# A change to a kernel

A Trainium2 kernel in raw Bass. Each change is traced through the code before it is run; then its result is given, and at the end why.

## The inputs

From the reference program:

~~~python
D_MODEL = 1024
BATCH = 1
SEQ = 256
DEPTH = 2
HEAD_DIM = 64
FOX_HEADS = 6
DIL_KV_HEADS = 4
DIL_PATTERNS = ((128, 1), (512, 4), (2048, 16))
DIL_Q_HEADS = DIL_KV_HEADS * len(DIL_PATTERNS)
MOBA_HEADS = 6
MOBA_BLOCK = 256
MOBA_TOPK = 3
Q_BLOCK = 128
ROPE_THETA = 500000.0
ROPE_DIM = HEAD_DIM // 4
N_BRANCH = 3
D_FF = -(-(8 * D_MODEL) // (3 * 256)) * 256
LN_EPS = 1e-5
DN_ALPHA = (2 * DEPTH) ** 0.25
DN_BETA = (8 * DEPTH) ** -0.25
IN_SIZES = (FOX_HEADS * HEAD_DIM, FOX_HEADS * HEAD_DIM, FOX_HEADS * HEAD_DIM, FOX_HEADS,
            DIL_Q_HEADS * HEAD_DIM, DIL_KV_HEADS * HEAD_DIM, DIL_KV_HEADS * HEAD_DIM,
            MOBA_HEADS * HEAD_DIM, MOBA_HEADS * HEAD_DIM, MOBA_HEADS * HEAD_DIM,
            N_BRANCH * D_MODEL)
D_IN = sum(IN_SIZES)
kernel_name = 'hybrid_fox_dilated_moba_deepnorm'
_drawn_inputs = setup_inputs
def setup_inputs(seed: int = 0) -> dict:
    key = jax.random.key(seed)
    ks = jax.random.split(key, 20)
    f32 = jnp.float32
    in_scales = (1.0, 1.0, DN_BETA, 0.1, 1.0, 1.0, DN_BETA, 1.0, 1.0, DN_BETA, 1.0)
    col_scale = jnp.concatenate([jnp.full((n,), sc, f32) for n, sc in zip(IN_SIZES, in_scales)])
    wa = FOX_HEADS * HEAD_DIM
    wb = DIL_KV_HEADS * HEAD_DIM
    wc = MOBA_HEADS * HEAD_DIM
    nrm = lambda k, shp: jax.random.normal(k, shp, f32)
    return {
        'x': nrm(ks[0], (BATCH, SEQ, D_MODEL)),
        'ln_in_g': 1.0 + 0.02 * nrm(ks[1], (D_MODEL,)),
        'ln_in_b': 0.02 * nrm(ks[2], (D_MODEL,)),
        'w_in': nrm(ks[3], (DEPTH, D_MODEL, D_IN)) * D_MODEL ** -0.5 * col_scale,
        'b_f': jax.random.uniform(ks[4], (DEPTH, FOX_HEADS), f32, 2.0, 6.0),
        'w_pa': nrm(ks[5], (DEPTH, wa, D_MODEL)) * wa ** -0.5,
        'w_pb': nrm(ks[6], (DEPTH, wb, D_MODEL)) * wb ** -0.5,
        'w_pc': nrm(ks[7], (DEPTH, wc, D_MODEL)) * wc ** -0.5,
        'w_o': nrm(ks[8], (DEPTH, D_MODEL, D_MODEL)) * D_MODEL ** -0.5 * DN_BETA,
        'ln1_g': 1.0 + 0.02 * nrm(ks[9], (DEPTH, D_MODEL)),
        'ln1_b': 0.02 * nrm(ks[10], (DEPTH, D_MODEL)),
        'w_gate': nrm(ks[11], (DEPTH, D_MODEL, D_FF)) * D_MODEL ** -0.5,
        'w_up': nrm(ks[12], (DEPTH, D_MODEL, D_FF)) * D_MODEL ** -0.5,
        'w_down': nrm(ks[13], (DEPTH, D_FF, D_MODEL)) * D_FF ** -0.5 * DN_BETA,
        'ln2_g': 1.0 + 0.02 * nrm(ks[14], (DEPTH, D_MODEL)),
        'ln2_b': 0.02 * nrm(ks[15], (DEPTH, D_MODEL)),
    }
def setup_inputs(seed=0):
    import zlib
    import numpy as np
    out = dict(_drawn_inputs(seed))
    spreads = {}
    factors = {'b_f': 32.824}
    for name, (base, spread) in spreads.items():
        noise = np.random.default_rng([zlib.crc32(name.encode()), seed]).standard_normal(out[name].shape)
        drawn = base * np.exp(spread * noise) if base else spread * noise
        out[name] = __import__('jax').numpy.asarray(drawn.astype(out[name].dtype))
    for name, factor in factors.items():
        out[name] = (out[name] * factor).astype(out[name].dtype)
    return out
~~~

## The kernel

This version passes the check below. Parts that the changes do not touch are left out, as marked.

~~~python
import math
from contextlib import ExitStack
import concourse.bass as bass
from concourse import mybir
F32 = mybir.dt.float32
F32R = mybir.dt.float32r
I32 = mybir.dt.int32
ALU = mybir.AluOpType
ACT = mybir.ActivationFunctionType
P = 128
D_MODEL, SEQ, DEPTH = 1024, 256, 2
HEAD_DIM, ROPE_HALF = 64, 8
ROPE_THETA = 500000.0
FOX_HEADS, DIL_KV_HEADS, MOBA_HEADS = 6, 4, 6
DIL_PATTERNS = ((128, 1), (512, 4), (2048, 16))
GROUPS = len(DIL_PATTERNS)
D_FF = 2816
LN_EPS = 1e-5
ALPHA = (2 * DEPTH) ** 0.25
SCALE = HEAD_DIM ** -0.5
TT = SEQ // P
KT = D_MODEL // P
NW = 512
D_IN = 6662
GATE0 = D_IN - 3 * D_MODEL
BIG = 1e30
TOP = 3e38
QKV = [
# ... lines 29 to 32 left out
    (1670, 512, [("qk", 1, 4, 512)]),
    (2182, 512, [("v", 1, 0, 256), ("qk", 2, 0, 256)]),
    (2694, 512, [("qk", 2, 2, 512)]),
    (3206, 384, [("v", 2, 0, 384)]),
]
BRANCH_KT = [3, 2, 3]
BRANCH_HEADS = [FOX_HEADS, DIL_KV_HEADS, MOBA_HEADS]
K_PAIR = [3, 6, 3]
HI_SLOTS, RAW_SLOTS = 5, 3
PAIRS = [h // 2 for h in BRANCH_HEADS]
ACT_SLOTS = [[0, 1, 2, 3], [4, 5, 6, 7]]
Y_SLOTS = [[0, 1, 2], [3, 4], [5, 0, 1]]
HELD = 3
WARM = (10, 3)
QUARTERS = 4
STAGES = 2
FFN_CHUNKS = D_FF // 256
TURNED = 2
def layer_pieces(layer, w):
    def rows(m, k0, nk, c0, width):
        return m[layer, k0 * P:(k0 + nk) * P, c0:c0 + width].rearrange("(k p) n -> p k n", p=P)
    out = {}
    order = []
    def piece(name, transfers, nk, cols):
        out[name] = (transfers, nk, cols)
        order.append(name)
    for c, (c0, width, _) in enumerate(QKV):
        if layer == 0 and c == 0:
            continue
        for half in range(2):
            piece(("qkv", c, half), [(rows(w["w_in"], 4 * half, 4, c0, width), 0, width)], 4, width)
    for b, name in enumerate(("w_pa", "w_pb", "w_pc")):
        for n in range(2):
            for half in range(2):
                c0 = GATE0 + b * D_MODEL + n * NW
                piece(("gate", b, n, half), [(rows(w["w_in"], 4 * half, 4, c0, NW), 0, NW)], 4, NW)
        for n in range(2):
            piece(("proj", b, n), [(rows(w[name], 0, BRANCH_KT[b], n * NW, NW), 0, NW)], BRANCH_KT[b], NW)
    for half in range(2):
        for n in range(2):
            piece(("wo", half, n), [(rows(w["w_o"], 4 * half, 4, n * NW, NW), 0, NW)], 4, NW)
    def gate_up(c):
        for half in range(2):
            piece(("gu", c, half), [(rows(w["w_gate"], 4 * half, 4, c * 256, 256), 0, 256),
                                    (rows(w["w_up"], 4 * half, 4, c * 256, 256), 256, 256)], 4, NW)
    def down(c):
        piece(("down", c), [(rows(w["w_down"], 2 * c, 2, 0, D_MODEL), 0, D_MODEL)], 2, D_MODEL)
    gate_up(0)
    gate_up(1)
    down(0)
    for c in range(2, FFN_CHUNKS):
        gate_up(c)
        if c < FFN_CHUNKS - HELD + 1:
            down(c - 1)
    for c in range(FFN_CHUNKS - HELD, FFN_CHUNKS):
        down(c)
    return order, out
class Counts:
    def __init__(self):
        self.n = {}
    def next(self, key):
        self.n[key] = self.n.get(key, 0) + 1
        return self.n[key]
def write_plan(orders, base):
# ... lines 97 to 99 left out
    def bank(b):
        return b, count.next(("bank", b))
    spare = [7, 6]
    dense = [0]
    def aux_bank():
        spare.append(spare.pop(0))
        return bank(spare[-1])
    def dense_bank():
        dense[0] += 1
        return bank(dense[0] % 3)
    def turn(src, buf, k0, nk, t, dst, dst_k0, ready):
        use = aux_bank()
        plan.append(("turn", src, buf, k0, nk, t, dst, dst_k0, use, ready, count.next("turn")))
        return use
# ... lines 114 to 116 left out
    def split_hi():
        i = split_next[0]
        if i < total:
            plan.append(("hi", i, release.get(i - HI_SLOTS)))
            lo_waiting.append(i)
            split_next[0] += 1
    freed = [0]
    def split_lo():
        finish_lo()
        if lo_waiting:
            plan.append(("lo", lo_waiting.pop(0), (0, 1)))
    half_split = []
    def start_lo():
        finish_lo()
        if lo_waiting:
            half_split.append(lo_waiting.pop(0))
            plan.append(("lo", half_split[0], (0,)))
    def finish_lo():
        if half_split:
            plan.append(("lo", half_split.pop(), (1,)))
# ... lines 137 to 139 left out
    def free_hi():
        if freed[0]:
            freed[0] -= 1
            split_hi()
    ahead = [True]
    weigh_next = [lambda: False]
    def prepare(i):
        if half_split and half_split[0] <= i:
            finish_lo()
        while lo_waiting and lo_waiting[0] <= i:
            split_lo()
        if attending[0]:
            start_lo()
        elif ahead[0]:
            split_lo()
        if not hi_held[0] and not weigh_next[0]():
            free_hi()
    def mm(i, t, lhs, outs, frees, lhs_ready, full=()):
        prepare(i)
        plan.append(("mm", i, t, lhs, outs, frees and not full, lhs_ready, full))
        if frees:
            release[i] = ("filled", full[-1]) if full else ("used", count.next("used"))
            freed[0] += 1
    norm = [0]
    def statistics(srcs, times):
        plan.append(("statistics", list(srcs.items()), times, norm[0] // TT))
    def scale(t, *halves):
        if 0 in halves:
            norm[0] += 1
            norm_n[t] = norm[0]
        for nh in halves:
            plan.append(("scale", t, norm[0], nh))
    def split_to(i):
        if half_split and half_split[0] <= i:
            finish_lo()
        while lo_waiting and lo_waiting[0] <= i:
            split_lo()
    A, B, C, D, E, F = 1, 3, 4, 3, 2, 2
    def second_norm(blocks, piece0):
        if blocks == A:
            scale(1, 0)
            split_to(piece0 + D)
            scale(1, 1)
        ahead[0] = blocks > D
        if blocks == B:
            turn_x(1, 0)
        if blocks == C:
            turn_x(1, 1)
    turned = {}
    norm_n = {}
    def turn_x(t, *halves):
        for j in halves:
            turned[t, j] = turn("x", 0, 4 * j, 4, t, "act", 4 * j,
                                ("x", 2 * (norm_n[t] - 1) + j + 1))
    def turn_rows(t, *parts):
        for k0, nk in parts:
            use = aux_bank()
            turned.update({("first", t, k): use for k in range(k0, k0 + nk)})
            plan.append(("turn_rows", t, k0, nk, use))
    def split_rows(t):
        plan.append(("split_rows", t))
        turned[t, 0] = turned[t, 1] = ("rows", t + 1)
# ... lines 202 to 212 left out
    for layer, order in enumerate(orders):
        at = {name: base[layer] + n for n, name in enumerate(order)}
# ... lines 215 to 218 left out
        def weigh(d):
            d["weigh_n"] = count.next("weigh")
            plan.append(("weigh", d))
# ... lines 222 to 250 left out
        def half_tick():
            k = tick_at[0] - 1
            if 0 <= k - 1 < len(units) and stage_of[k - 1]["b"] == 1:
                weigh(stage_of[k - 1])
                free_hi()
            if 0 <= k < len(units) and stage_of[k]["s2"] is not None:
                plan.append(("late_exp", stage_of[k]))
            if k - 2 == PAIRS[0] * TT - 1:
                value_products(k - 2)
        def value_products(k):
            if 0 <= k < len(units) and stage_of[k]["t"] == TT - 1 and "o" not in stage_of[k]:
                d = stage_of[k]
                d["o"] = aux_bank()
                plan.append(("values", d, g0 + d["b"], count.next("values")))
                for t in range(TT):
                    y_turned[d["b"], t] = d["o"]
# ... lines 267 to 270 left out
        def dilated_next():
            k = tick_at[0] - 1
            return mid[0] and 0 <= k - 1 < len(units) and stage_of[k - 1]["b"] == 1
        weigh_next[0] = dilated_next
        def attend(ticks):
            attending[0] = ticks and (mid[0] or tick_at[0] < len(units) + 3)
            if ticks and mid[0]:
                half_tick()
                mid[0] = False
            elif ticks and tick_at[0] < len(units) + 3:
                tick()
                mid[0] = True
            finish_lo()
        def flush():
            for entry in list(later):
                entry[0] -= 1
                if entry[0] == 0:
                    later.remove(entry)
                    entry[1]()
        def qkv_done(c, t, use):
# ... lines 291 to 301 left out
            if ev is not None:
# ... lines 303 to 306 left out
                def turn_qk(ev=ev):
                    ev["bank"] = aux_bank()
                    qk_last[ev["b"]] = ev["bank"]
                    plan.append(("turn_qk", ev))
                later.append([2 if c > 2 else 1, turn_qk])
        def qkv(c, t, halves, use, frees, tick_too):
            for half in halves:
                mm(at[("qkv", c, half)], t, ("act", ACT_SLOTS[half]),
# ... lines 315 to 330 left out
            def first_mm(t, quarter, use):
                plan.append(("first_mm", t, quarter, use, turned["first", t, 2 * quarter]))
# ... lines 333 to 387 left out
        def gates(b):
            for n in range(2):
                use = [dense_bank() for t in range(TT)]
                for half in range(2):
                    for t in range(TT):
                        mm(at[("gate", b, n, half)], t, ("act", ACT_SLOTS[half]), [(use[t], 0, NW, half == 0, half == 1)],
                           t == TT - 1, turned[t, half], (use[t],) if half else ())
                        if half:
                            plan.append(("gate", n, t, use[t], merged_done.get((n, t)) if b == 2 else None))
                        attend(True)
                        flush()
        def turn_merged(n, t):
            turned["m", n, t] = turn("merged", 0, 4 * n, 4, t, "act", 4 * n, ("merge", merged_done[n, t]))
# ... lines 401 to 435 left out
        def gu_bank():
            gu_use[0] += 1
            return bank(4 + gu_use[0] % 2)
        def gate_up(c, t, half, use, frees):
            mm(at[("gu", c, half)], t, ("act", ACT_SLOTS[half]), [(use, 0, NW, half == 0, half == 1)],
               frees, turned[t, half], (use,) if half else ())
            if half:
                hid[c, t] = use
                plan.append(("hidden", c, t, use, count.next("hid")))
        def gate_up_turned(c, j, half, use):
            i = at[("gu", c, half)]
            prepare(i)
            plan.append(("mm_turned", i, j, half, use, [turned[t, half] for t in range(TT)]))
            if j:
                release[i] = ("filled", use[1]) if half else ("used", count.next("used"))
                freed[0] += 1
            if half:
                plan.append(("hidden_turned", c, j, use, count.next("hid"), count.next("hid_turned")))
                for t in range(TT):
                    turned["h", c, t] = ("hid_lo_done", count.n["hid_turned"])
        def turn_hid(c, t):
            if c >= TURNED:
                return
            turned["h", c, t] = turn("hid", c % 2, 0, 2, t, "y", 2 * (c % 3), ("bank", hid[c, t]))
        down_use = {t: None for t in range(TT)}
        def down(c, t, frees):
            if c == 0:
                down_use[t] = [bank(2 * n + t) for n in range(2)]
            last = c == FFN_CHUNKS - 1
            mm(at[("down", c)], t, ("y", [2 * (c % 3), 2 * (c % 3) + 1]),
               [(down_use[t][n], n * NW, NW, c == 0, last) for n in range(2)],
               frees, turned["h", c, t], tuple(down_use[t]) if last else ())
# ... lines 468 to 506 left out
TABLE_COLS = P + SEQ + GROUPS * SEQ + 2 * TT * ROPE_HALF
def norm_params(d, j):
    if j == 0:
        return d["ln_in_g"], d["ln_in_b"]
    layer, second = (j - 1) // 2, (j - 1) % 2
    name = "ln2" if second else "ln1"
    return d[name + "_g"][layer], d[name + "_b"][layer]
def trunk(nc, d):
    orders, pieces, base = [], [], []
    for layer in range(DEPTH):
        order, table = layer_pieces(layer, d)
        base.append(len(pieces))
        orders.append(order)
        pieces += [table[name] for name in order]
    PLAN = write_plan(orders, base)
    with ExitStack() as ctx:
        def sb(name, shape, dtype=F32):
            return ctx.enter_context(nc.sbuf_tensor(name, shape, dtype))
        def sem(name):
            return ctx.enter_context(nc.semaphore(name))
        bank = [ctx.enter_context(nc.psum_tensor(f"bank{b}", [P, 512], F32)) for b in range(8)]
        raw = [sb(f"raw{s}", [P, 2048]) for s in range(RAW_SLOTS)]
        w_hi = [sb(f"w_hi{s}", [P, 2048], F32R) for s in range(HI_SLOTS)]
        w_lo = [sb(f"w_lo{s}", [P, 2048], F32R) for s in range(HI_SLOTS)]
        x = [sb(f"x{t}", [P, D_MODEL]) for t in range(TT)]
        act_parts = sb("act_parts", [P, KT, 2, SEQ], F32R)
        hi = {"act": act_parts[:, :, 0, :], "y": sb("y_hi", [P, 6, SEQ], F32R)}
        lo = {"act": act_parts[:, :, 1, :], "y": sb("y_lo", [P, 6, SEQ], F32R)}
        values = [sb(f"values{s}", [P, TT, 384]) for s in range(2)]
        qk_hi = [sb(f"qk_hi{s}", [P, 8, SEQ], F32R) for s in range(2)]
# ... lines 537 to 541 left out
        prob = [[both_probs[t][:, e, :] for e in range(2)] for t in range(TT)]
        gain_bias = shared[:, 0:2 * D_MODEL].rearrange("p (a n) -> p a n", a=2)
        prob_t_squares = sb("prob_t_squares", [P, D_MODEL])
        prob_t = prob_t_squares[:, 0:6 * P].rearrange("p (a n) -> p a n", a=3)
        squares_out = prob_t_squares[:, :]
        act_fns = sb("act_fns", [P, 2048])
        act_fn = [act_fns[:, s * 512:(s + 1) * 512] for s in range(4)]
        first_raw = [(shared, act_fns)[q // 2][:, (q % 2) * 1024:(q % 2 + 1) * 1024].rearrange("p (k n) -> p k n", k=2)
                     for q in range(QUARTERS)]
        merged = [sb(f"merged{t}", [P, D_MODEL]) for t in range(TT)]
        tables = sb("tables", [P, TABLE_COLS])
        cum_row = sb("cum_row", [P, SEQ], F32R)
        pick = sb("pick", [P, FOX_HEADS], F32R)
        neg_max = sb("neg_max", [P, 8])
        denom = sb("denom", [P, 8])
        rdenom = sb("rdenom", [P, 8])
        f_bias = sb("f_bias", [P, DEPTH, FOX_HEADS])
        f_in = sb("f_in", [P, TT, FOX_HEADS])
        f_neg_abs = sb("f_neg_abs", [P, TT, FOX_HEADS])
        f_exp = sb("f_exp", [P, TT, FOX_HEADS])
        neg_logf = sb("neg_logf", [P, TT, FOX_HEADS])
        logf_hi = sb("logf_hi", [P, TT, P], F32R)
        logf_lo = sb("logf_lo", [P, TT, P], F32R)
        upper_r = sb("upper_r", [P, SEQ], F32R)
        rope_cos = sb("rope_cos", [P, 8, 2, ROPE_HALF])
        rope_sin = sb("rope_sin", [P, 8, 2, ROPE_HALF])
        stats = sb("stats", [P, TT, 2, 6])
        mean_var = sb("mean_var", [P, TT, 2])
        var_eps = sb("var_eps", [P, TT])
        half_var = sb("half_var", [P, TT])
        rstd = sb("rstd", [P, TT])
        newton = sb("newton", [P, TT])
        row_sum = sb("row_sum", [P, TT, 2])
        neg_mean = sb("neg_mean", [P, TT])
        square_sum = sb("square_sum", [P, TT])
        exponent = sb("exponent", [P, 1])
        col = 0
        def table(width):
            nonlocal col
            col += width
            return tables[:, col - width:col]
        ident = table(P)
        upper, pick_table = squares_out[:, 0:SEQ], squares_out[:, SEQ:SEQ + FOX_HEADS]
        norm_rows = squares_out[0:4, 288:288 + NW + 4]
        rows_hi, rows_lo = w_hi[HI_SLOTS - 1][:, 0:NW], w_lo[HI_SLOTS - 1][:, 0:NW]
        row_pick = w_hi[HI_SLOTS - 1][:, NW:NW + 4]
        causal = table(SEQ)
        dil_mask = table(GROUPS * SEQ).rearrange("p (g k) -> p g k", g=GROUPS)
# ... lines 590 to 600 left out
        filled = [sem(f"filled{b}") for b in range(8)]
        drained = [sem(f"drained{b}") for b in range(8)]
        hi_done = sem("hi_done")
        lo_done = sem("lo_done")
        piece_used = sem("piece_used")
        turn_hi = sem("turn_hi")
        roped = sem("roped")
        first_masked = sem("first_masked")
        exp_done = sem("exp_done")
        summed = sem("summed")
        silu_done = sem("silu_done")
        hid_done = sem("hid_done")
        hid_hi_done = sem("hid_hi_done")
        hid_lo_done = sem("hid_lo_done")
        merge_done = sem("merge_done")
        x_ready = sem("x_ready")
        mean_ready = sem("mean_ready")
        inverse_done = sem("inverse_done")
        weighed = sem("weighed")
        y_hi_done = sem("y_hi_done")
        squares_ready = sem("squares_ready")
        root_ready = sem("root_ready")
        x_loaded = [[sem(f"x_loaded{t}_{nh}") for nh in range(2)] for t in range(TT)]
        gb_loaded = sem("gb_loaded")
        ident_loaded = sem("ident_loaded")
        norms_loaded = sem("norms_loaded")
        tables_loaded = sem("tables_loaded")
        neg_abs_ready = sem("neg_abs_ready")
        log_ready = sem("log_ready")
        logf_ready = sem("logf_ready")
        logf_hi_done = sem("logf_hi_done")
        logf_lo_done = sem("logf_lo_done")
        logf_zeroed = sem("logf_zeroed")
        qk_hi_done = sem("qk_hi_done")
        cum_hi_done = sem("cum_hi_done")
        act_own = sem("act_own")
        dve_own = sem("dve_own")
        pool_own = sem("pool_own")
        out_done = sem("out_done")
        def slot_of(i, n_slots):
            return i % n_slots
        raw_count, so_far = [], [0] * RAW_SLOTS
        for i, (transfers, _, _) in enumerate(pieces):
            so_far[slot_of(i, RAW_SLOTS)] += 16 * len(transfers)
            raw_count.append((raw_full[slot_of(i, RAW_SLOTS)], so_far[slot_of(i, RAW_SLOTS)]))
        def weights(ring, i, n_rows):
            _, nk, cols = pieces[i]
            return ring[slot_of(i, n_rows)][:, 0:nk * cols]
        def wait_lo(engine, i):
            engine.wait_ge(lo_done, 2 * (i + 1))
        def source(src, buf, k, t):
            if src == "x":
                return x[t][:, k * P:(k + 1) * P]
            if src == "merged":
                return merged[t][:, k * P:(k + 1) * P]
            return act_fn[2 * buf + t][:, 256 + k * P:256 + (k + 1) * P]
        def group_view(ap, groups, width):
            return ap[:, 0:groups * width].rearrange("p (g k) -> p g k", g=groups)
        first_turns = [[step[4] for step in PLAN if step[0] == "turn_rows" and step[1] == t] for t in range(TT)]
        block = ctx.enter_context(nc.Block())
        @block.sync
        def _(sp):
            def load_gain_bias(j):
                g, b = norm_params(d, j)
                if j % 2:
                    b_pt, n_pt = last_probs
                    sp.wait_ge(filled[b_pt], n_pt)
                else:
                    sp.wait_ge(x_ready, 2 * TT * j)
                sp.dma_start(gain_bias[:, 0, :], g.partition_broadcast(P)).then_inc(gb_loaded, 16)
                sp.dma_start(gain_bias[:, 1, :], b.partition_broadcast(P)).then_inc(gb_loaded, 16)
            last_probs = None
            def load_x(t):
                for nh in range(2):
                    half = slice(nh * NW, (nh + 1) * NW)
                    sp.dma_start(x[t][:, half], d["x"][t * P:(t + 1) * P, half]).then_inc(x_loaded[t][nh], 16)
            def load_first(q):
                src = d["w_in"][0, 2 * q * P:2 * (q + 1) * P, 0:NW].rearrange("(k p) n -> p k n", p=P)
                sp.dma_start(first_raw[q], src).then_inc(first_loaded[q], 16)
# ... lines 680 to 687 left out
            norms, put_off = TT, None
            for step in PLAN:
                if step[0] == "hi":
                    i = step[1]
                    transfers, nk, cols = pieces[i]
                    if i == RAW_SLOTS:
                        sp.dma_start(tables[:, P:], d["tables"][:, P:TABLE_COLS]).then_inc(tables_loaded, 16)
# ... lines 695 to 700 left out
                    if i >= RAW_SLOTS:
                        wait_lo(sp, i - RAW_SLOTS)
                    dst = weights(raw, i, RAW_SLOTS).rearrange("p (k n) -> p k n", k=nk)
                    for src, c0, width in transfers:
                        sp.dma_start(dst[:, :, c0:c0 + width], src).then_inc(raw_count[i][0], 16)
                    if put_off is not None:
                        put_off -= 1
                        if put_off == 0:
                            load_gain_bias(norms // TT)
                            put_off = None
                elif step[0] == "scale" and step[3]:
                    norms += 1
                    if norms % TT == 0 and (norms // TT) % 2 == 0 and norms // TT <= 2 * DEPTH:
                        put_off = RAW_SLOTS
                elif step[0] == "turn_p" and step[1]["last"]:
                    last_probs = step[1]["pt"]
                    put_off = RAW_SLOTS
            for t in range(TT):
                for nh in range(2):
                    sp.wait_ge(x_ready, 2 * (TT * 2 * DEPTH + t) + nh + 1)
                    sp.dma_start(d["out"][t * P:(t + 1) * P, nh * NW:(nh + 1) * NW],
                                 x[t][:, nh * NW:(nh + 1) * NW]).then_inc(out_done, 16)
            sp.wait_ge(out_done, 16 * TT * 2)
        @block.gpsimd
        def _(pool):
            own = 0
            def link(ins):
                nonlocal own
                own += 1
                ins.then_inc(pool_own, 1)
                pool.wait_ge(pool_own, own)
            for part in (logf_hi, logf_lo):
                pool.memset(part[:, :, :].bitcast(F32), 0.0).then_inc(logf_zeroed, 1)
            link(pool.memset(exponent[:, :], -0.5))
            squares = 0
            tables_known = False
            for step in PLAN:
                if step[0] in ("spread", "sum") and not tables_known:
                    pool.wait_ge(tables_loaded, 48)
                    tables_known = True
                if step[0] == "spread" and step[6] is not None and step[6]["rope"]:
                    ev = step[6]
                    b, n = ev["use"]
                    heads = 2 * ev["np"]
                    t = ev["t"]
                    v = stage[ev["e"] % STAGES][:, 0:heads * HEAD_DIM].rearrange(
                        "p (h d) -> p h d", d=HEAD_DIM)[:, :, 0:2 * ROPE_HALF].rearrange(
                        "p h (a i) -> p h a i", a=2)
                    c4 = cos[:, t, :].unsqueeze(1).unsqueeze(1).broadcast_to([P, heads, 2, ROPE_HALF])
                    s4 = sin[:, t, :].unsqueeze(1).unsqueeze(1).broadcast_to([P, heads, 2, ROPE_HALF])
                    rc, rs = rope_cos[:, 0:heads], rope_sin[:, 0:heads]
                    pool.wait_ge(drained[b], n)
                    link(pool.tensor_tensor(rc, v, c4, ALU.mult))
                    link(pool.tensor_tensor(rs, v, s4, ALU.mult))
                    link(pool.tensor_tensor(v[:, :, 0, :], rc[:, :, 0, :], rs[:, :, 1, :], ALU.subtract))
                    pool.tensor_tensor(v[:, :, 1, :], rc[:, :, 1, :], rs[:, :, 0, :], ALU.add).then_inc(roped, 1)
                    pool.wait_ge(roped, ev["rope_n"])
                elif step[0] == "first_norm":
                    t = step[1]
                    pool.wait_ge(first_var, t + 1)
                    pool.tensor_tensor(rstd[:, t:t + 1], var_eps[:, t:t + 1], exponent[:, :],
                                       ALU.pow).then_inc(first_root, 1)
                elif step[0] == "statistics":
                    for t, _ in step[1]:
                        squares += 1
                        pool.wait_ge(squares_ready, squares)
                        link(pool.tensor_scalar(var_eps[:, t:t + 1], square_sum[:, t:t + 1], 1.0 / D_MODEL,
                                                step[2] * step[2] * LN_EPS, ALU.mult, ALU.add))
                        pool.tensor_tensor(rstd[:, t:t + 1], var_eps[:, t:t + 1], exponent[:, :],
                                           ALU.pow).then_inc(root_ready, 1)
                elif step[0] == "sum":
                    u = step[1]
                    w, pr = u["w"], both_probs[u["t"]]
                    pool.wait_ge(exp_done, 2 * u["u"] + 2)
                    link(pool.tensor_tensor(pr[:, :, 0:w], pr[:, :, 0:w], pr[:, :, w:2 * w], ALU.add))
                    pool.tensor_tensor(pr[:, :, 0:w], pr[:, :, 0:w], pr[:, :, 2 * w:3 * w],
                                       ALU.add).then_inc(summed, 1)
        @block.scalar
        def _(act):
            own = 0
            def link(ins):
                nonlocal own
                own += 1
                ins.then_inc(act_own, 1)
                act.wait_ge(act_own, own)
            means = 0
            for step in PLAN:
                kind = step[0]
                if kind == "hi":
                    i = step[1]
                    act.wait_ge(*raw_count[i])
                    if i >= HI_SLOTS:
                        how, r = step[2]
                        if how == "filled":
                            act.wait_ge(filled[r[0]], r[1])
                        else:
                            act.wait_ge(piece_used, r)
                    act.copy(weights(w_hi, i, HI_SLOTS), weights(raw, i, RAW_SLOTS)).then_inc(hi_done, 1)
                elif kind == "turn":
                    _, src, buf, k0, nk, t, dst, dk, (b, n), _, idx = step
                    act.wait_ge(filled[b], n)
                    act.copy(hi[dst][:, dk:dk + nk, t * P:(t + 1) * P],
                             group_view(bank[b], nk, P)).then_inc(turn_hi, 1)
                elif kind == "spread":
                    _, layer, c, t, (b, n), segs, ev, last_values = step
                    act.wait_ge(filled[b], n)
                    if last_values is not None:
                        act.wait_ge(filled[last_values[0]], last_values[1])
                    for s, (what, br, first, col0, width) in enumerate(segs):
                        src = bank[b][:, col0:col0 + width]
                        if what == "qk":
                            if ev["prev"] is not None:
                                pb_, pn = ev["prev"]["bank"]
                                act.wait_ge(filled[pb_], pn)
                            out = stage[ev["e"] % STAGES][:, 0:width]
                        elif what == "v":
                            out = values[(3 * layer + br) % 2][:, t, first:first + width]
                        else:
                            out = f_in[:, t, :]
# ... lines 820 to 831 left out
                elif kind == "forget":
                    _, layer, _ = step
                    act.wait_ge(neg_abs_ready, layer + 1)
                    link(act.activation(f_exp[:, :, :], f_neg_abs[:, :, :], ACT.Exp))
                    act.activation(f_exp[:, :, :], f_exp[:, :, :], ACT.Ln, bias=1.0).then_inc(log_ready, 1)
                    if layer == 0:
                        act.wait_ge(tables_loaded, 48)
# ... lines 839 to 845 left out
                elif kind == "scores" and not (step[1]["b"] == 1 and step[1]["t"]) or kind == "late_exp":
                    u = step[1]
                    for e, (b, n) in enumerate(u["s2"] or u["s"]):
# ... lines 849 to 852 left out
                        else:
                            act.wait_ge(drained[b], n)
                        act.activation(pr, pr, ACT.Exp, bias=neg_max[:, slot:slot + 1], scale=-1.0,
                                       accum_out=denom[:, slot:slot + 1]).then_inc(exp_done, 1)
                elif kind == "turn_p":
                    u = step[1]
                    b, n = u["pt"]
                    act.wait_ge(filled[b], n)
                    if u["values_of"] is not None:
                        vb, vn = u["values_of"]["o"]
                        act.wait_ge(filled[vb], vn)
                    t = u["t"]
                    act.copy(prob_t[:, t:2 * t + 1, :], group_view(bank[b], t + 1, 2 * P)).then_inc(drained[b], 1)
                elif kind == "weigh":
# ... lines 867 to 870 left out
                    for e in range(2):
                        slot = 2 * (u["u"] % 4) + e
                        pr = prob[u["t"]][e][:, 0:u["w"]]
                        ins = act.activation(pr, pr, ACT.Identity, scale=rdenom[:, slot:slot + 1])
                    ins.then_inc(weighed, 1)
                elif kind == "values":
                    _, u, _, _ = step
                    b, n = u["o"]
                    act.wait_ge(filled[b], n)
                    act.copy(hi["y"][:, Y_SLOTS[u["b"]][u["p"]], :], bank[b][:, 0:SEQ]).then_inc(y_hi_done, 1)
                elif kind == "gate":
                    _, nh, t, (b, n), last_merge = step
                    act.wait_ge(filled[b], n)
                    if last_merge is not None:
                        act.wait_ge(merge_done, last_merge)
                    act.activation(act_fn[2 * nh + t][:, :], bank[b][:, :], ACT.Tanh, scale=0.5).then_inc(drained[b], 1)
                elif kind == "turn_rows":
                    _, t, k0, nk, (b, n) = step
                    act.wait_ge(filled[b], n)
                    act.copy(merged[t][:, k0 * P:(k0 + nk) * P], bank[b][:, 0:nk * P]).then_inc(drained[b], 1)
                elif kind == "split_rows":
                    t = step[1]
                    for b, n in first_turns[t]:
                        act.wait_ge(drained[b], n)
                    act.copy(hi["act"][:, :, t * P:(t + 1) * P], group_view(merged[t], KT, P)).then_inc(first_hi, 1)
                elif kind == "statistics":
                    for t, _ in step[1]:
                        means += 1
                        act.wait_ge(mean_ready, means)
                        act.activation(squares_out, x[t][:, :], ACT.Square, bias=neg_mean[:, t:t + 1],
                                       accum_out=square_sum[:, t:t + 1]).then_inc(squares_ready, 1)
                elif kind == "hidden":
                    _, c, t, (b, n), _ = step
                    act.wait_ge(filled[b], n)
                    act.activation(act_fn[2 * (c % 2) + t][:, 0:256], bank[b][:, 0:256],
                                   ACT.Silu).then_inc(silu_done, 1)
                elif kind == "hidden_turned":
                    _, c, j, (gate, _), _, turned_n = step
                    a = act_fn[2 * (c % 2) + j]
                    act.wait_ge(drained[gate[0]], gate[1])
                    act.activation(a[:, 0:256], a[:, 0:256], ACT.Silu).then_inc(silu_done, 1)
                    act.wait_ge(hid_done, turned_n)
                    act.copy(hi["y"][:, 2 * (c % 3) + j, :], a[:, 256:512]).then_inc(hid_hi_done, 1)
        @block.vector
        def _(dve):
            own = 0
            def mark(ins):
                nonlocal own
                own += 1
                ins.then_inc(dve_own, 1)
            def settle():
                dve.wait_ge(dve_own, own)
            means = 0
            def link(ins):
                mark(ins)
                settle()
            for step in PLAN:
                kind = step[0]
                if kind == "lo":
                    i, parts = step[1], step[2]
                    half = pieces[i][1] * pieces[i][2] // 2
                    cols = slice(parts[0] * half, (parts[-1] + 1) * half)
                    dve.wait_ge(hi_done, i + 1)
                    dve.tensor_tensor(weights(w_lo, i, HI_SLOTS)[:, cols], weights(raw, i, RAW_SLOTS)[:, cols],
                                      weights(w_hi, i, HI_SLOTS)[:, cols].bitcast(F32),
                                      ALU.subtract).then_inc(lo_done, len(parts))
                elif kind == "turn":
                    _, src, buf, k0, nk, t, dst, dk, (b, n), _, idx = step
                    dve.wait_ge(turn_hi, idx)
                    full = group_view(bank[b], nk, P)
                    dve.tensor_tensor(lo[dst][:, dk:dk + nk, t * P:(t + 1) * P], full,
                                      hi[dst][:, dk:dk + nk, t * P:(t + 1) * P].bitcast(F32),
                                      ALU.subtract).then_inc(drained[b], 1)
                elif kind == "turn_qk":
                    ev = step[1]
                    b, n = ev["bank"]
                    pairs, cols = slice(ev["pair"], ev["pair"] + ev["np"]), slice(ev["t"] * P, (ev["t"] + 1) * P)
                    dve.wait_ge(qk_hi_done, ev["e"])
                    dve.tensor_tensor(qk_lo[ev["g"] % 2][:, pairs, cols], group_view(bank[b], ev["np"], P),
                                      qk_hi[ev["g"] % 2][:, pairs, cols].bitcast(F32),
                                      ALU.subtract).then_inc(drained[b], 1)
                elif kind == "forget":
                    _, layer, (fb, fn) = step
                    dve.wait_ge(tables_loaded, 48)
                    dve.wait_ge(drained[fb], fn)
                    link(dve.tensor_tensor(f_in[:, :, :], f_in[:, :, :],
                                           f_bias[:, layer, :].unsqueeze(1).broadcast_to([P, TT, FOX_HEADS]),
                                           ALU.add))
                    dve.scalar_tensor_tensor(out=f_neg_abs[:, :, :], in0=f_in[:, :, :], scalar=-1.0, in1=f_in[:, :, :],
                                             op0=ALU.mult, op1=ALU.min).then_inc(neg_abs_ready, 1)
                    dve.wait_ge(log_ready, layer + 1)
                    link(dve.scalar_tensor_tensor(out=neg_logf[:, :, :], in0=f_in[:, :, :], scalar=0.0,
                                                  in1=f_exp[:, :, :], op0=ALU.min, op1=ALU.subtract))
                    dve.tensor_scalar(neg_logf[:, :, :], neg_logf[:, :, :], -1.0 / SCALE, None,
# ... lines 965 to 1033 left out
                elif kind == "hidden_turned":
# ... lines 1035 to 1044 left out
                    dve.tensor_tensor(a[:, 256:512], a[:, 0:256], a[:, 256:512],
                                      ALU.mult).then_inc(hid_done, 1)
                    dve.wait_ge(hid_hi_done, turned_n)
                    dve.tensor_tensor(lo["y"][:, slot, :], a[:, 256:512], hi["y"][:, slot, :].bitcast(F32),
                                      ALU.subtract).then_inc(hid_lo_done, 1)
# ... lines 1050 to 1055 left out
                elif kind == "statistics":
                    _, uses, times, j = step
                    for t, src in uses:
# ... lines 1059 to 1069 left out
                        means += 1
                        dve.wait_ge(mean_ready, means)
                        dve.wait_ge(gb_loaded, 32 * j)
                        for nh in range(2):
                            half = slice(nh * NW, (nh + 1) * NW)
                            mark(dve.scalar_tensor_tensor(out=merged[t][:, half], in0=x[t][:, half],
                                                          scalar=neg_mean[:, t:t + 1], in1=gain_bias[:, 0, half],
                                                          op0=ALU.add, op1=ALU.mult))
                        dve.wait_ge(squares_ready, means)
                        mark(dve.tensor_scalar(half_var[:, t:t + 1], square_sum[:, t:t + 1], -0.5 / D_MODEL,
                                               -0.5 * times * times * LN_EPS, ALU.mult, ALU.add))
                        settle()
                        dve.wait_ge(root_ready, means)
                        link(dve.scalar_tensor_tensor(out=newton[:, t:t + 1], in0=rstd[:, t:t + 1],
                                                      scalar=half_var[:, t:t + 1], in1=rstd[:, t:t + 1],
# ... lines 1085 to 1155 left out
        def _(pe):
            def take(use):
                b, n = use
                if n > 1:
                    pe.wait_ge(drained[b], n - 1)
                return bank[b], filled[b]
            cum_use = {}
            pe.wait_ge(logf_zeroed, 2)
            for step in PLAN:
# ... lines 1165 to 1169 left out
                elif kind == "spread_rows":
                    pe.wait_ge(rows_hi_done, 1)
                    pe.wait_ge(rows_lo_done, 1)
                    for a, uses in enumerate(step[1]):
                        for j, use in enumerate(uses):
                            out, done = take(use)
                            r = 2 * a + j
                            for p, part in enumerate((rows_hi, rows_lo)):
                                ins = pe.matmul(out[:, :], row_pick[:, r:r + 1].broadcast_to([P, P]), part,
                                                start=p == 0, stop=p == 1)
                            ins.then_inc(done, 1)
                    pe.wait_ge(ident_loaded, 16)
                elif kind == "turn_rows":
                    _, t, k0, nk, use = step
                    if (t, k0) == (0, 0):
                        pe.wait_ge(first_quarter, 1)
                    else:
                        pe.wait_ge(x_ready, 2 * t + k0 // 4 + 1)
                    out, done = take(use)
                    for k in range(nk):
                        ins = pe.transpose(out[:, k * P:(k + 1) * P], source("x", 0, k0 + k, t), ident)
                    ins.then_inc(done, 1)
                elif kind == "first_mm":
# ... lines 1193 to 1196 left out
                        take(use)
                    for k in range(2):
                        at_k = 2 * q + k
                        ins = pe.matmul(bank[use[0]][:, :], merged[t][:, at_k * P:(at_k + 1) * P],
                                        first_raw[q][:, k, :], start=at_k == 0, stop=at_k == KT - 1)
                    if q == QUARTERS - 1:
                        ins.then_inc(filled[use[0]], 1)
                if kind == "mm":
                    _, i, t, (lhs, slots), outs, frees, (lb, ln), full = step
                    _, nk, cols = pieces[i]
                    pe.wait_ge({"rows": first_split, "hid_lo_done": hid_lo_done}[lb] if isinstance(lb, str)
                               else drained[lb], ln)
                    wait_lo(pe, i)
                    wh = weights(w_hi, i, HI_SLOTS).rearrange("p (k n) -> p k n", k=nk)
                    wl = weights(w_lo, i, HI_SLOTS).rearrange("p (k n) -> p k n", k=nk)
                    for use, _, _, start, _ in outs:
                        if start:
                            take(use)
                    for o, (use, c0, width, start, stop) in enumerate(outs):
                        for k, at_k in enumerate(slots):
                            xh = hi[lhs][:, at_k, t * P:(t + 1) * P]
                            xl = lo[lhs][:, at_k, t * P:(t + 1) * P]
                            for p, (a, w) in enumerate(((xh, wh), (xh, wl), (xl, wh))):
                                ins = pe.matmul(bank[use[0]][:, 0:width], a, w[:, k, c0:c0 + width],
                                                start=start and k == 0 and p == 0,
                                                stop=stop and k == nk - 1 and p == 2)
                        if use in full:
                            ins.then_inc(filled[use[0]], 1)
                    if frees:
                        ins.then_inc(piece_used, 1)
                elif kind == "mm_turned":
                    _, i, j, half, use, ready = step
                    for b, n in ready:
                        pe.wait_ge(drained[b], n)
                    wait_lo(pe, i)
                    wh = weights(w_hi, i, HI_SLOTS).rearrange("p (k n) -> p k n", k=4)
                    wl = weights(w_lo, i, HI_SLOTS).rearrange("p (k n) -> p k n", k=4)
                    if half == 0:
                        for part in range(2):
                            take(use[part])
                    blocks = [(part, k, slice(part * 256 + j * P, part * 256 + (j + 1) * P))
                              for part in range(2) for k in range(4)]
                    lengths = (False, True) if half and j == 0 else (True, False)
                    for long in lengths:
                        begins = half == 0 and long
                        ends = half == 1 and long == lengths[1]
                        for part, k, cols in blocks:
                            out, at_k = bank[use[part][0]], ACT_SLOTS[half][k]
                            if long:
                                ins = pe.matmul(out[:, :], wh[:, k, cols], act_parts[:, at_k, :, :],
                                                start=begins and k == 0, stop=ends and k == 3)
                            else:
                                ins = pe.matmul(out[:, 0:SEQ], wl[:, k, cols], hi["act"][:, at_k, :],
                                                start=begins and k == 0, stop=ends and k == 3)
                            if ends and k == 3:
                                ins.then_inc(filled[use[part][0]], 1)
                    if j and not half:
                        ins.then_inc(piece_used, 1)
                elif kind == "turn":
                    _, src, buf, k0, nk, t, dst, dk, use, (what, r), idx = step
                    if what == "bank":
                        pe.wait_ge(drained[r[0]], r[1])
                    else:
                        pe.wait_ge({"x": x_ready, "merge": merge_done}[what], r)
                    out, done = take(use)
                    for k in range(nk):
                        ins = pe.transpose(out[:, k * P:(k + 1) * P], source(src, buf, k0 + k, t), ident)
                    ins.then_inc(done, 1)
                elif kind == "turn_qk":
                    ev = step[1]
                    if ev["rope"]:
                        pe.wait_ge(roped, ev["rope_n"])
                    else:
                        pe.wait_ge(drained[ev["use"][0]], ev["use"][1])
# ... lines 1271 to 1275 left out
                elif kind == "forget_sum":
# ... lines 1277 to 1279 left out
                    out, done = take(use)
                    for p, part in enumerate((logf_hi, logf_lo)):
                        pe.matmul(out[:, 0:SEQ], part[:, 0, :], upper_r[:, :], start=p == 0, stop=False)
                    for p, part in enumerate((logf_hi, logf_lo)):
                        ins = pe.matmul(out[:, P:SEQ], part[:, 1, :], upper_r[:, 0:P], start=False, stop=p == 1)
                    ins.then_inc(done, 1)
                elif kind == "scores" and step[1]["b"] != 1:
                    u, g = step[1], step[2]
                    if u["t"]:
                        continue
                    br, pair = u["b"], u["p"]
                    qb, qn = u["qk"]
# ... lines 1292 to 1297 left out
                    for t in range(TT):
                        w = (t + 1) * P
                        cols = slice(t * P, t * P + w)
                        for p, (a, k) in enumerate(((qk_hi, qk_hi), (qk_hi, qk_lo), (qk_lo, qk_hi))):
                            for e, (b, n) in enumerate(u["s"]):
                                rows = slice(e * HEAD_DIM, (e + 1) * HEAD_DIM)
                                ins = pe.matmul(bank[b][:, cols], a[g % 2][rows, pair, t * P:(t + 1) * P],
                                                k[g % 2][rows, K_PAIR[br] + pair, 0:w], start=p == 0,
                                                stop=p == 2 and br > 0)
# ... lines 1307 to 1358 left out
    row = np.arange(P)[:, None]
# ... lines 1360 to 1373 left out
_INS = ["x", "ln_in_g", "ln_in_b", "w_in", "b_f", "w_pa", "w_pb", "w_pc", "w_o", "ln1_g", "ln1_b",
        "w_gate", "w_up", "w_down", "ln2_g", "ln2_b"]
def kernel(**inputs):
# ... lines 1377 to 1390 left out
    for name, a in arrays.items():
        d[name[3:]] = nc.dram_tensor(name, a.shape, mybir.dt.from_np(a.dtype), kind="ExternalInput").ap()
    d["out"] = nc.dram_tensor("out", [SEQ, D_MODEL], F32, kind="ExternalOutput").ap()
# ... lines 1394 to 1397 left out
~~~

## The check

Each version is built for the chip and then run in the instruction-level simulator with its race detector on. The run must end, and the outputs must be finite and agree with the reference within bounds. A version can fail by a data race, a semaphore race, a deadlock, NaN or inf, wrong values, a read of memory that it has not written, or a refusal by the build. The simulator fills memory that was never written with NaN and refuses most reads of bytes that still belong to an earlier tile.

## Change 1, to the kernel above

~~~diff
--- before.py
+++ after.py
@@ -48,6 +48,8 @@
 STAGES = 2
 FFN_CHUNKS = D_FF // 256
 TURNED = 2
+LOWER, UPPER = slice(0, HEAD_DIM), slice(HEAD_DIM, P)
+ROW_TURNS = ((0, LOWER), (1, UPPER), (1, LOWER), (0, UPPER))
 def layer_pieces(layer, w):
     def rows(m, k0, nk, c0, width):
         return m[layer, k0 * P:(k0 + nk) * P, c0:c0 + width].rearrange("(k p) n -> p k n", p=P)
@@ -1212,6 +1214,22 @@
                     for use, _, _, start, _ in outs:
                         if start:
                             take(use)
+                    if len(outs) == 2:
+                        for k, at_k in enumerate(slots):
+                            xh = hi[lhs][:, at_k, t * P:(t + 1) * P]
+                            xl = lo[lhs][:, at_k, t * P:(t + 1) * P]
+                            for p, (a, w) in enumerate(((xh, wh), (xh, wl), (xl, wh))):
+                                for o, rows in ROW_TURNS:
+                                    use, c0, width, start, stop = outs[o]
+                                    first = (o, rows) in ROW_TURNS[:2]
+                                    ins = pe.matmul(bank[use[0]][:, 0:width], a[rows], w[rows, k, c0:c0 + width],
+                                                    start=start and k == 0 and p == 0 and first,
+                                                    stop=stop and k == nk - 1 and p == 2 and not first)
+                                    if use in full and k == nk - 1 and p == 2 and not first:
+                                        ins.then_inc(filled[use[0]], 1)
+                        if frees:
+                            ins.then_inc(piece_used, 1)
+                        continue
                     for o, (use, c0, width, start, stop) in enumerate(outs):
                         for k, at_k in enumerate(slots):
                             xh = hi[lhs][:, at_k, t * P:(t + 1) * P]
@@ -1234,22 +1252,23 @@
                     if half == 0:
                         for part in range(2):
                             take(use[part])
-                    blocks = [(part, k, slice(part * 256 + j * P, part * 256 + (j + 1) * P))
-                              for part in range(2) for k in range(4)]
                     lengths = (False, True) if half and j == 0 else (True, False)
                     for long in lengths:
                         begins = half == 0 and long
                         ends = half == 1 and long == lengths[1]
-                        for part, k, cols in blocks:
-                            out, at_k = bank[use[part][0]], ACT_SLOTS[half][k]
-                            if long:
-                                ins = pe.matmul(out[:, :], wh[:, k, cols], act_parts[:, at_k, :, :],
-                                                start=begins and k == 0, stop=ends and k == 3)
-                            else:
-                                ins = pe.matmul(out[:, 0:SEQ], wl[:, k, cols], hi["act"][:, at_k, :],
-                                                start=begins and k == 0, stop=ends and k == 3)
-                            if ends and k == 3:
-                                ins.then_inc(filled[use[part][0]], 1)
+                        for k in range(4):
+                            at_k = ACT_SLOTS[half][k]
+                            for part, rows in ROW_TURNS:
+                                out = bank[use[part][0]]
+                                cols = slice(part * 256 + j * P, part * 256 + (j + 1) * P)
+                                first = (part, rows) in ROW_TURNS[:2]
+                                flags = dict(start=begins and k == 0 and first, stop=ends and k == 3 and not first)
+                                if long:
+                                    ins = pe.matmul(out[:, :], wh[rows, k, cols], act_parts[rows, at_k, :, :], **flags)
+                                else:
+                                    ins = pe.matmul(out[:, 0:SEQ], wl[rows, k, cols], hi["act"][rows, at_k, :], **flags)
+                                if flags["stop"]:
+                                    ins.then_inc(filled[use[part][0]], 1)
                     if j and not half:
                         ins.then_inc(piece_used, 1)
                 elif kind == "turn":
~~~

### Trace

1. The hunks, in order.
- Hunk 1 adds `LOWER` (partitions 0-63), `UPPER` (64-127) and `ROW_TURNS` = (0,L), (1,U), (1,L), (0,U).
- Hunk 2 adds a path in `mm` for `len(outs) == 2`. Each K=128 product becomes two K=64 products. It touches `bank[use[0]]`, `filled` and `piece_used`, and ends with `continue`.
- Hunk 3 replaces the `blocks` loop in `mm_turned` with a loop over k and `ROW_TURNS`. It touches the two banks of `use`, `wh`, `wl`, `act_parts`, `hi["act"]` and `filled`.

2. Names and shapes. `a[rows]` on a [128,128] view gives [64,128]. `w[rows, k, c0:c0 + width]` gives [64,512]. In `mm_turned`, `wh[rows, k, cols]` is [64,128] and `act_parts[rows, at_k, :, :]` is [64,2,256], which makes 512 output columns, one full bank. Both operands start at the same partition, 0 or 64, and the output starts at partition 0. The Trainium skill's TensorE page takes the row tile from the operands' start partitions, at 0/32/64/96, so these are legal row tiles. `scores` already issues F32R products on `rows = slice(e * HEAD_DIM, ...)`. Operands are legal.

3. Which `mm` steps take the new path? `down` passes two outs. With `down_use[t] = [bank(2 * n + t) ...]`, t=0 gets banks 0 and 2, and t=1 gets banks 1 and 3. `gates` and `gate_up` pass one out and keep the old path. `proj` and `qkv` are partly left out, so their outs are not judged.

4. Start flags in `down`, c=0, t=0, k=0, p=0. The order is:
- bank 0, L, start=True
- bank 2, U, start=True
- bank 2, L, start=False
- bank 0, U, start=False

`(o, rows) in ROW_TURNS[:2]` compares tuples with equal slices, so it works. Each bank gets one start, on its first product, with M=128, so all four quadrants are cleared. At k=0, p=1 no start is raised. A middle trip, c=5, has `start` False throughout. At c=10, k=1, p=2, the two non-first products stop: bank 2 L, then bank 0 U. The sum over L and U equals the old K=128 sum apart from rounding. Values are right if every addition lands.

5. Flags in `mm_turned`. For half 0, `lengths` = (True, False), so the long product at k=0 starts each part once. The short product then adds on columns 0-255. For half 1, j=0, `lengths` = (False, True) and the long product ends. For half 1, j=1, the short product ends. In both, k=3 raises stop once per part. Before, each part also incremented `filled` once. The counts agree with the plan: one increment per use.

6. Does the semaphore fire before all writes of its bank? In `down`, `filled` of bank 2 rises on (1,L), after (1,U) in program order. `filled` of bank 0 rises on (0,U), the last of the group. The TensorE page says matmuls start and end in pc order, even when tiles overlap. `piece_used` is attached to the final (0,U), so the weight slot is released after all reads. In `mm`, `frees` is stored as `frees and not full`, so `piece_used` and `filled` do not meet on one instruction. In `mm_turned`, `piece_used` needs `not half` and `filled` needs half 1. No premature release appears here.

7. Waits. `wait_lo(pe, i)`, the wait for the stationary operand and the `take` loop all stand ahead of the new branch. The `continue` skips the old outs loop and the rest of the chain, which is `elif` for an `mm`. No wait was dropped or added and each increment is still made, so no semaphore is starved and no deadlock follows.

8. Can two row tiles touch one bank at the same time? Walk `down`, t=0, p=0:
- M1: rows 0-63 into bank 0
- M2: rows 64-127 into bank 2
- M3: rows 0-63 into bank 2
- M4: rows 64-127 into bank 0

M1 and M2 use disjoint row groups and separate banks, so they may run together, as intended. M3 needs rows 0-63, which M1 frees. M2 started slightly after M1 (about 4 ns on the TensorE page) and has the same 512 columns, so it is still streaming or draining when M3 can start. M2 and M3 both write bank 2, in the same four quadrants, from different row tiles.

9. Is anything between M2 and M3 an ordering? There is no semaphore wait on PE between them; the loop over `ROW_TURNS` issues four matmuls in a row. Program order covers start and end order, but not exclusion in time across row tiles. The PSUM page states that different row tiles may not access one bank at the same time, that software must keep them apart, and that two TensorE writes from different row tiles of one tiling mode into one bank and quadrant raise the collision error. M3 also accumulates into columns M2 has only just written.

10. The group edge: M4 is rows 64-127 into bank 0, and the next p begins with rows 0-63 into bank 0. That is the same pattern again, on the other bank. With nk=2 and three parts, `down` has six groups of four, and every group has the (1,U) to (1,L) pair.

11. `mm_turned` repeats it. With parts in banks A and B, the order is A from L, B from U, B from L, A from U, then A from L for the next k. The full-width long products have 512 columns. These come earlier in the layer than `down`, since the first turned chunk precedes it, though `proj` may come sooner still if its hidden outs number two.

12. Does existing code already do this? In `scores`, the head e=0 rows go only to `u["s"][0]` and e=1 rows only to `u["s"][1]`. Each row tile keeps its own bank over all three p, so no bank receives two row tiles within that group. The change is the first printed place where one bank is accumulated from two row tiles back to back, so the older pattern does not close the question.

13. Weighing. Flags, counts, shapes, releases and waits all hold. What remains is unordered writes by row tiles 0 and 64 into the same bank and quadrants, present in every turn of both new loops. A detector that follows PSUM bank conflicts should report it at the first such pair. If it treats the PE queue as ordered, the sums are right and the version would pass. The forecast is a PSUM bank conflict between row tiles, in the data race class.

Verdict before the run: it fails with a data race (chance of passing: 32 in 100).

### Result

The version failed with a data race.

~~~text
PsumBankConflict: PSUM bank conflict (core 0): PE WRITE(bank2) and the earlier PE WRITE(bank2) both use PSUM bank 2, partitions 0-31, and nothing orders them: the earlier instruction is PE instruction #1285 and engine PE is only synchronized with PE instructions through #1255. PSUM collision: two Tensor Engine matmuls from different row tiles (stationary operands at SBUF partitions 64 and 0, tiling mode 64x128) write the same PSUM bank quadrant (partitions 0-127 and 0-127) without ordering. The PE array runs different row tiles of one tiling mode concurrently; on trn2 this is NRT error 1004 (PSUM_COLLISION) at 4 or more fp32 columns per matmul and silently wrong sums at 1-2 columns.
Prior Instruction I-4948 :  PE Matmult out=[dt.float32@bank2_set:[[512, 128], [1, 512]]] in=[dt.float32r@w_hi0_set+131584:[[2048, 64], [1, 512]], dt.float32r@y_hi_set+98304:[[1536, 64], [1, 128]]] start_tensor_calc=True stop_tensor_calc=False tile_size=(64, 128) tile_position=(64, 0) 
Current Instruction I-4949 :  PE Matmult out=[dt.float32@bank2_set:[[512, 128], [1, 512]]] in=[dt.float32r@w_hi0_set+512:[[2048, 64], [1, 512]], dt.float32r@y_hi_set:[[1536, 64], [1, 128]]] start_tensor_calc=False stop_tensor_calc=False tile_size=(64, 128) tile_position=(0, 0) 
~~~

## Trying a fix

Steps 8 and 9 found it: #1285 is `down`'s (1, UPPER), tile position (64, 0), in bank 2; I-4949 is (1, LOWER), position (0, 0), with PE synchronized only through #1255. A repair needs a completion wait at each tile switch. `release` also names the second bank's `filled`, so that bank must finish last.

~~~diff
--- before.py
+++ after.py
@@ -50,5 +50,5 @@
 TURNED = 2
 LOWER, UPPER = slice(0, HEAD_DIM), slice(HEAD_DIM, P)
-ROW_TURNS = ((0, LOWER), (1, UPPER), (1, LOWER), (0, UPPER))
+ROW_TURNS = (((0, LOWER), (1, UPPER)), ((0, UPPER), (1, LOWER)))
 def layer_pieces(layer, w):
     def rows(m, k0, nk, c0, width):
@@ -639,4 +639,5 @@
         dve_own = sem("dve_own")
         pool_own = sem("pool_own")
+        rows_turned = sem("rows_turned")
         out_done = sem("out_done")
         def slot_of(i, n_slots):
@@ -1163,4 +1164,6 @@
                 return bank[b], filled[b]
             cum_use = {}
+            swapped = {}
+            rows_turned_n = 0
             pe.wait_ge(logf_zeroed, 2)
             for step in PLAN:
@@ -1216,16 +1219,22 @@
                             take(use)
                     if len(outs) == 2:
-                        for k, at_k in enumerate(slots):
-                            xh = hi[lhs][:, at_k, t * P:(t + 1) * P]
-                            xl = lo[lhs][:, at_k, t * P:(t + 1) * P]
-                            for p, (a, w) in enumerate(((xh, wh), (xh, wl), (xl, wh))):
-                                for o, rows in ROW_TURNS:
-                                    use, c0, width, start, stop = outs[o]
-                                    first = (o, rows) in ROW_TURNS[:2]
-                                    ins = pe.matmul(bank[use[0]][:, 0:width], a[rows], w[rows, k, c0:c0 + width],
-                                                    start=start and k == 0 and p == 0 and first,
-                                                    stop=stop and k == nk - 1 and p == 2 and not first)
-                                    if use in full and k == nk - 1 and p == 2 and not first:
-                                        ins.then_inc(filled[use[0]], 1)
+                        swap = swapped.get(outs[0][0], False)
+                        swapped[outs[0][0]] = not swap
+                        for phase, turns in enumerate(ROW_TURNS[::-1] if swap else ROW_TURNS):
+                            for k, at_k in enumerate(slots):
+                                xh = hi[lhs][:, at_k, t * P:(t + 1) * P]
+                                xl = lo[lhs][:, at_k, t * P:(t + 1) * P]
+                                for p, (a, w) in enumerate(((xh, wh), (xh, wl), (xl, wh))):
+                                    for o, rows in turns:
+                                        use, c0, width, start, stop = outs[o]
+                                        ins = pe.matmul(bank[use[0]][:, 0:width], a[rows], w[rows, k, c0:c0 + width],
+                                                        start=start and k == 0 and p == 0 and phase == 0,
+                                                        stop=stop and k == nk - 1 and p == 2 and phase == 1)
+                                        if use in full and k == nk - 1 and p == 2 and phase == 1:
+                                            ins.then_inc(filled[use[0]], 1)
+                            if phase == 0:
+                                ins.then_inc(rows_turned, 1)
+                                rows_turned_n += 1
+                                pe.wait_ge(rows_turned, rows_turned_n)
                         if frees:
                             ins.then_inc(piece_used, 1)
@@ -1254,20 +1263,24 @@
                             take(use[part])
                     lengths = (False, True) if half and j == 0 else (True, False)
-                    for long in lengths:
-                        begins = half == 0 and long
-                        ends = half == 1 and long == lengths[1]
-                        for k in range(4):
-                            at_k = ACT_SLOTS[half][k]
-                            for part, rows in ROW_TURNS:
-                                out = bank[use[part][0]]
-                                cols = slice(part * 256 + j * P, part * 256 + (j + 1) * P)
-                                first = (part, rows) in ROW_TURNS[:2]
-                                flags = dict(start=begins and k == 0 and first, stop=ends and k == 3 and not first)
-                                if long:
-                                    ins = pe.matmul(out[:, :], wh[rows, k, cols], act_parts[rows, at_k, :, :], **flags)
-                                else:
-                                    ins = pe.matmul(out[:, 0:SEQ], wl[rows, k, cols], hi["act"][rows, at_k, :], **flags)
-                                if flags["stop"]:
-                                    ins.then_inc(filled[use[part][0]], 1)
+                    for phase, turns in enumerate(ROW_TURNS[::-1] if half else ROW_TURNS):
+                        for long in lengths:
+                            begins = half == 0 and long and phase == 0
+                            ends = half == 1 and long == lengths[1] and phase == 1
+                            for k in range(4):
+                                at_k = ACT_SLOTS[half][k]
+                                for part, rows in turns:
+                                    out = bank[use[part][0]]
+                                    cols = slice(part * 256 + j * P, part * 256 + (j + 1) * P)
+                                    flags = dict(start=begins and k == 0, stop=ends and k == 3)
+                                    if long:
+                                        ins = pe.matmul(out[:, :], wh[rows, k, cols], act_parts[rows, at_k, :, :], **flags)
+                                    else:
+                                        ins = pe.matmul(out[:, 0:SEQ], wl[rows, k, cols], hi["act"][rows, at_k, :], **flags)
+                                    if flags["stop"]:
+                                        ins.then_inc(filled[use[part][0]], 1)
+                        if phase == 0:
+                            ins.then_inc(rows_turned, 1)
+                            rows_turned_n += 1
+                            pe.wait_ge(rows_turned, rows_turned_n)
                     if j and not half:
                         ins.then_inc(piece_used, 1)
~~~

Each phase keeps one row tile per bank, and the second follows a completion wait. The next step on those banks starts with the tile that wrote last, so it needs no wait. Both phases end on the second bank, so `filled` again covers the last weight read. The new increment never shares an instruction with `filled` or `piece_used`. The risk is a left-out two-output caller or bank pairing that breaks the alternation. Chance of passing: 86 in 100.

The patched version passed the check.

The run confirms that no reported conflict is left; it was not made on a chip. The patch cures the fault: within one use of a bank, the row tile changes only behind `rows_turned`, and a new use first waits for `drained` in `take`. A completion wait is not the only possible repair, as the try's "needs" has it: an explicit drain of PE at each tile switch would also order the two row tiles. It keeps the K=64 products and gives up the overlap across that wait, once per step. No run tested apart the alternation, the `mm_turned` hunk or the new order that ends on the second bank. Callers of `mm` in left-out lines were not judged.

## Why change 1 failed

The rule is on the Trainium skill's PSUM page: different row tiles of one tiling mode run concurrently and may not write one bank and quadrant together. In-order start and end on PE do not separate them in time. Before the change each product of these two loops contracted over all 128 partitions in a single row tile, so queue order was enough. A chip would be harmed as well: the page measured error 1004 at 4 or more fp32 columns, and the two reported products have 512.

The trace in hindsight. Steps 8 and 9 decided it.

Step 6 is false in "the weight slot is released after all reads" for the step with `full` set. There `frees` is stored as false, no `piece_used` is raised, and `release` names `("filled", full[-1])`. In `down(10)`, t = 1, that is bank 3, whose count rises on (1, LOWER), before (0, UPPER) has read its weights. `mm_turned` has the same slip at half 1, j = 1, where `release` names `use[1]`. No run reported it; the patched version ends on the second bank in both places. Step 13 repeats the slip where it says that the releases hold.

Step 11 is false in "the first turned chunk precedes it". `turn_hid` returns for `c >= TURNED`, so chunks 0 and 1 use the untransposed path, and the piece order puts `down(0)` before chunk 2. The first run therefore stopped before it reached the `mm_turned` loop.

The result settles the doubt in step 13 about a checker that "treats the PE queue as ordered": it does not for two writes from different row tiles of one tiling mode into one bank and quadrant. The doubt about `proj` rested on left-out lines. The pair is not from it, and likely its products have one output each, since its pieces come earlier in the order.

To carry over. When a matmul is split into row tiles, check that two products from different row tiles of one tiling mode, adjacent in the queue or not, never write the same PSUM bank and quadrant without a wait or an explicit drain between them, even when they belong to one accumulation on one queue. Check too that the semaphore which releases an operand's slot is raised by the last product that reads it, by a later one on the same queue, or behind a wait or an explicit drain that covers that product.
